# A change to a kernel

A Trainium2 kernel in raw Bass. Each change is traced through the code before it is run; then its result is given, and at the end why.

## The inputs

From the reference program:

~~~python
D_MODEL = 1024
BATCH = 1
SEQ = 1024
DEPTH = 2
CHUNK = 64
Q_BLOCK = 128
FOX_HEADS = 8
FOX_HEAD_DIM = 64
FOX_WIDTH = FOX_HEADS * FOX_HEAD_DIM
POOL_WINDOWS = (2, 4, 8, 16)
POOL_GROUPS = len(POOL_WINDOWS)
POOL_WIDTH = D_MODEL - FOX_WIDTH
POOL_GROUP_DIM = POOL_WIDTH // POOL_GROUPS
EVEN_IN_WIDTH = 3 * FOX_WIDTH + FOX_HEADS + POOL_WIDTH
LRU_WIDTH = D_MODEL
LRU_HEADS = 4
LRU_HEAD_DIM = LRU_WIDTH // LRU_HEADS
CONV_WIDTH = 4
LRU_C = 8.0
D_FF = -(-8 * D_MODEL // (3 * 256)) * 256
RMS_EPS = 1e-6
DEPTH_2 = 1
MLSTM_HEADS = 4
MLSTM_WIDTH = D_MODEL
MLSTM_HEAD_DIM = MLSTM_WIDTH // MLSTM_HEADS
MLSTM_CHUNK = 128
S5_WIDTH = D_MODEL // 2
S5_GROUP = 16
S5_GROUPS = S5_WIDTH // S5_GROUP
S5_STATE = 64
DT_MIN = 0.001
DT_MAX = 0.1
N_BRANCHES = 2
NORM_EPS = 1e-6
IN_TOTAL = 3 * MLSTM_WIDTH + 2 * MLSTM_HEADS + 2 * S5_WIDTH + N_BRANCHES * D_MODEL
_first_inputs = second_inputs
_narrow_inputs = second_inputs
_drawn_inputs = setup_inputs
def setup_inputs(seed=0):
    out = dict(first_inputs(seed))
    for name, value in second_inputs(seed + 1).items():
        if name != "x":
            out[name + "_2"] = value
    return out
def setup_inputs(seed=0):
    import zlib
    import numpy as np
    out = dict(_drawn_inputs(seed))
    spreads = {}
    factors = {'od_b_a': 22.238, 'od_b_x': 8.0, 'b_i_2': 3.681, 'b_glu_2': 2.885}
    for name, (base, spread) in spreads.items():
        noise = np.random.default_rng([zlib.crc32(name.encode()), seed]).standard_normal(out[name].shape)
        drawn = base * np.exp(spread * noise) if base else spread * noise
        out[name] = __import__('jax').numpy.asarray(drawn.astype(out[name].dtype))
    for name, factor in factors.items():
        out[name] = (out[name] * factor).astype(out[name].dtype)
    return out
~~~

## The kernel

This version passes the check below. Parts that the changes do not touch are left out, as marked.

~~~python
import concourse.bass as bass
from concourse import mybir
import numpy as np
F32 = mybir.dt.float32
F32R = mybir.dt.float32r
BF16 = mybir.dt.bfloat16
ACT = mybir.ActivationFunctionType
ALU = mybir.AluOpType
P = 128
S = 1024
D = 1024
HALF = 512
KT = D // P
# ... lines 14 to 135 left out
    def before(self, name, j, i=0):
# ... lines 137 to 158 left out
def block_program(nc, A, out_x):
# ... lines 160 to 207 left out
    def pair(b):
        return ps[:, 2 * b:2 * b + 2, :].rearrange("p b n -> p (b n)")
# ... lines 210 to 225 left out
    part_dram = nc.dram_tensor("part_dram", [KT, P, S], F32, kind="Internal").ap()
    gains_dram = nc.dram_tensor("gains_dram", [len(GAINS), S], F32, kind="Internal").ap()
    gains_stored, gains_turned, gains_copied = (sem(f"gains_{n}") for n in ("stored", "turned", "copied"))
    g_dram = nc.dram_tensor("g_dram", [KT, P, S], F32, kind="Internal").ap()
# ... lines 230 to 240 left out
    def chunks_once(sp, name, i, first=0, last=None):
        for j in range(first, len(stream.body[name]) if last is None else last):
            parts = stream.body[name][j]
            s, before = stream.slot(name, j), stream.before(name, j, i)
            if before is not None:
                sp.wait_ge(split, before)
            for w, kt, n, r0, rstep, c0, cstep, at in parts:
                rows = bass.ds(r0 + rstep * i, kt * P) if rstep else slice(r0, r0 + kt * P)
                cols = bass.ds(c0 + cstep * i, n) if cstep else slice(c0, c0 + n)
                sp.dma_start(raw[s][:, at:at + kt * n].rearrange("p (k n) -> p k n", k=kt),
                             w[rows, cols].rearrange("(k p) n -> p k n", p=P)).then_inc(loaded[s], 32 // len(parts))
    def load_chunks(sp, name, first=0, last=None):
        if stream.count[name] == 1:
            chunks_once(sp, name, 0, first, last)
        else:
            with sp.Fori(0, stream.count[name]) as i:
                chunks_once(sp, name, i)
# ... lines 258 to 279 left out
    def columns(pe, s, bank, r_hi, r_lo, kt=KT, at=0, step=P, ready=None, part=None):
        for k in range(*(part or (0, kt))):
            if ready is not None:
                n = len(ready)
                pe.wait_ge(ready[k % n][0], ready[k % n][1] + k // n + 1)
# ... lines 285 to 296 left out
    def boundary(tag, post, pre, out=None, free=(), room=(), seam=None, at=(57856, 70144, 74240, 8192, 12288)):
# ... lines 298 to 308 left out
        totals = dict(x0=48 if post else 16, x1=48 if post else 16, x2=32 if post else 0, gain=(17 if adds else 16) if post else 0, tile_done=KT - 1 if post else KT, y_tiled=n_post if adds else 0,
# ... lines 310 to 337 left out
        def sp(e):
# ... lines 339 to 468 left out
        def pe(e):
# ... lines 470 to 483 left out
            def ready(c):
# ... lines 485 to 524 left out
            for k in range(KT):
# ... lines 526 to 528 left out
                for c in range(2):
                    if k == 0:
                        ready(c)
# ... lines 532 to 536 left out
            ready(2)
# ... lines 538 to 584 left out
                e.tensor_tensor(Y[:, i, :], Y[:, i, :], pair(out["pair"](i)), ALU.add).then_inc(q["y_tiled"], 1)
# ... lines 586 to 673 left out
        return dict(sp=sp, act=act, pe=pe, pool=pool, dve=dve, tmp_free=done)
    def gain_rows():
# ... lines 676 to 686 left out
        return dict(pe=pe, act=act)
    def fox(tmp_free):
# ... lines 689 to 737 left out
        def sp(e):
# ... lines 739 to 745 left out
        def pool(e):
            for s, v in tmp_free:
# ... lines 748 to 913 left out
        def act(e):
            a = steps_of(e, "act")
            for s, v in tmp_free:
# ... lines 917 to 998 left out
        def dve(e):
            o = dve_steps(e)
            bias = par[0:8, COLUMN["row_bias"]:COLUMN["row_bias"] + 1]
            for s, v in tmp_free:
# ... lines 1003 to 1075 left out
        out = dict(adds=False, work=out_pass, pair=tile_pair, last=(multiplied, stream.number(N, 18 + KT + 4)),
                   splits=lambda e: split_chunks(e, N, 18 + KT))
        return dict(sp=sp, pool=pool, pe=pe, act=act, dve=dve, out=out, free=attended + [(cat_ready, KT)])
    def ffn(l, tmp_free, slot_free):
# ... lines 1080 to 1082 left out
        f_hi, f_lo, th, a, f = (f_hi0, f_hi1), (f_lo0, f_lo1), (th0, th1), (a0, a1), (f0, f1)
# ... lines 1084 to 1131 left out
        def act_block(e, b, par_, name, at, i):
            for t in range(2):
                e.wait_ge(multiplied, stream.number(name, at + 2 * t, i))
                e.wait_ge(*gated(b - 1, t))
                e.activation(th[t][:, :], pair(2 * t), ACT.Tanh, scale=0.5).then_inc(tanh_done, 1)
                e.wait_ge(*f_full(b, t))
                e.activation(f_hi[par_][:, t, :], f[t][:, :], ACT.Copy).then_inc(f_hi_done, 1)
        def dve_block(e, b, par_, name, at, i):
            for t in range(2):
                e.wait_ge(tanh_done, 2 * b + t + 1)
                e.scalar_tensor_tensor(a[t][:, :], th[t][:, :], 1.0, pair(2 * t), ALU.add, ALU.mult).then_inc(f_dve, 1)
# ... lines 1143 to 1156 left out
        def sp(e):
# ... lines 1158 to 1173 left out
        def act(e):
            for s, v in tmp_free:
# ... lines 1176 to 1183 left out
        def dve(e):
            for s, v in tmp_free:
# ... lines 1186 to 1196 left out
        out = dict(adds=True, work=pe_last, pair=tile_pair, last=(multiplied, stream.number(tail, 1)))
        return dict(sp=sp, pool=pool, pe=pe, act=act, dve=dve, out=out, free=[(y_added, KT * (B - l + FF_BLOCKS))])
    def prelude():
# ... lines 1200 to 1275 left out
        return dict(angles=angles, rotated=rotated, act=act)
    def lru(tmp_free):
# ... lines 1278 to 1281 left out
        names = ("x_read", "gate_sq", "gate_arg", "gate_tanh", "conv", "xc_hi", "xc_ready", "gates_read", "decay",
# ... lines 1283 to 1341 left out
        def act_in(e, j, name, i):
# ... lines 1343 to 1352 left out
            for t in range(2):
                e.wait_ge(s["gate_arg"], 2 * j + t + 1)
                e.activation(T[t][:, :], T[t][:, :], ACT.Tanh, scale=GELU_C).then_inc(s["gate_tanh"], 1)
        def act_chain(e, j, name, at, i):
            e.wait_ge(s["gate_tanh"], 2 * j + 2)
# ... lines 1358 to 1378 left out
        def dve_in(e, o, j):
# ... lines 1380 to 1393 left out
            for t in range(2):
                e.wait_ge(s["gate_tanh"], 2 * j + t + 1)
# ... lines 1396 to 1438 left out
        def sp(e):
# ... lines 1440 to 1442 left out
        def pool(e):
            split_chunks(e, first, SLOTS)
            for w, v in tmp_free:
# ... lines 1446 to 1449 left out
        def pe(e):
            pe_in(e, 0, first, 0, begun=3)
            pe_gates(e, 0, first, 4, 0)
            with e.Fori(0, L - 1) as i:
                pe_in(e, i + 1, loop, i)
                pe_out(e, i, loop, 4, i)
                pe_gates(e, i + 1, loop, 6, i, after_out=True)
            pe_in(e, L, end, 0)
            pe_gates(e, L, end, 4, 0)
            pe_out(e, L - 1, end, 5, 0)
        def act(e):
            for w, v in tmp_free:
                e.wait_ge(w, v)
            act_in(e, 0, first, 0)
            act_chain(e, 0, first, 4, 0)
            with e.Fori(0, L - 1) as i:
                e.wait_ge(s["out_ready"], 2 * i + 4)
                act_in(e, i + 1, loop, i)
                act_chain(e, i + 1, loop, 6, i)
            e.wait_ge(s["out_ready"], 2 * L + 2)
            act_in(e, L, end, 0)
            act_chain(e, L, end, 4, 0)
        def dve(e):
            o = dve_steps(e)
            for w, v in tmp_free:
                e.wait_ge(w, v)
            o(e.memset(xpad[:, :, 0:3], 0.0))
            dve_in(e, o, 0)
            dve_chain(e, o, 0)
            e.wait_ge(y_zeroed, 1)
            with e.Fori(0, L - 1) as i:
                o.enter(i, IN_STEPS + CHAIN_STEPS)
                dve_in(e, o, i + 1)
                dve_out(e, i, loop, 4, i)
                dve_chain(e, o, i + 1)
            o.leave(L - 1)
            dve_in(e, o, L)
            dve_chain(e, o, L, lambda a, b: dve_out(e, L - 1, end, 5, 0, a, b))
        out = dict(adds=True, work=pe_last, pair=tile_pair, last=(multiplied, stream.number(tail, 1)))
        return dict(sp=sp, pool=pool, pe=pe, act=act, dve=dve, out=out, free=[(s["out_ready"], 2 * LRU_HEADS + 2), (s["y_added"], 8 * L + KT)])
    def s5(tmp_free):
        KB = 1024
# ... lines 1492 to 1498 stand in the diff
        def put(name, shape, dt=F32):
            assert keep[name] + 4 * int(np.prod(shape[1:])) <= TMP_BYTES, name
            return nc.alloc_sbuf_tensor_at(f"s5_{name}", shape, dt, offset=tmp_at + keep[name])
        E, ub0, ub1, U8 = put("E", [P, STATE_TILES, 2, NC]), put("ub0", [P, LC, NC]), put("ub1", [P, LC, NC]), put("U8", [P, 4, 2, NC])
        Ca, turned, T = put("Ca", [P, 4, 2, LC, 32]), put("turned", [P, 4, HALF]), put("T", [P, 4, 256])
        w, t, s, dec = put("w", [P, 4, HALF]), put("t", [P, 2, S]), put("s", [P, 2, 4, 136]), put("dec", [P, 4, NC])
        Kp, pw, mag8 = put("Kp", [P, 11 * 32]), put("pw", [P, 2, STATE_TILES, LC + 1]), put("mag8", [P, STATE_TILES])
        Gs0, Gs1, gates = put("Gs0", [P, S]), put("Gs1", [P, S]), put("gates", [8, S])
        ub, Gs = (ub0, ub1), (Gs0, Gs1)
        def quarter(name, m, n, shape, dt=F32):
            return nc.alloc_sbuf_tensor_at(name, shape, dt, offset=y_at + (m * S5_TILES + n) * S * 4)
        aB, tmp_b = quarter("s5_aB", 0, 2, [P, 2, 2, LC, 32]), quarter("s5_tmp_b", 0, 3, [P, 2, LC, 32])
        bn, cn = quarter("s5_bn", 1, 2, [P, STATE_TILES, 2, 32]), quarter("s5_cn", 1, 3, [P, STATE_TILES, 2, 32])
# ... lines 1512 to 1520 stand in the diff
        chunk = {n: j for j, n in enumerate(S5_CHUNKS)}
        evacuated = {n: j + 1 for j, n in enumerate(("u0", "u1", "gt", "g0", "Ta0", "g1", "Tb0", "K0", "g2", "g3", "Ta1", "g4", "Tb1", "g5", "K1",
                                                     "u2", "Ta2", "g6", "Tb2", "g7", "K2", "u3", "Ta3", "Tb3", "K3"))}
        bank_of = {n: j % 2 for j, n in enumerate(("u0", "u1", "gt", "g0", "Ta0", "g1", "Tb0", "K0", "g2", "g3", "Ta1", "g4", "Tb1", "g5", "K1",
                                                   "u2", "Ta2", "g6", "Tb2", "g7", "K2", "u3", "Ta3", "z0", "Tb3", "z1", "K3", "z2", "z3"))}
        bank_of["z3"], bank_of["gt"] = 0, 2
        (evac, maps_loaded, maps_ready, ca_ready, aB_ready, transposed, k_done, u8_loaded, t_loaded, v_done, s_ready, out_done, yk_done, y_turned,
         y_dve, y_act, g_stored0, g_stored1, z_tanh, z_done) = (sem(f"s5_{n}") for n in (
             "evac", "maps_loaded", "maps_ready", "ca_ready", "aB_ready", "transposed", "k_done", "u8_loaded", "t_loaded", "v_done", "s_ready",
             "out_done", "yk_done", "y_turned", "y_dve", "y_act", "g_stored0", "g_stored1", "z_tanh", "z_done"))
        part, glu_act, glu_dve = (sem(f"glu_{n}") for n in ("part", "act", "dve"))
        def y_full(c):
            return y_dve, 4 * c + 1
        def y_arg(c):
            return y_dve, 4 * c + 2
        def y_gelu(c):
            return y_dve, 4 * c + 3
        def ys_ready(c):
            return y_dve, 4 * c + 4
        def y_squared(c):
            return y_act, 3 * c + 1
        def y_tanh(c):
            return y_act, 3 * c + 2
# ... lines 1544 to 1552 stand in the diff
            return glu_dve, (2, 4, 8, 11)[n]
# ... lines 1554 to 1560 stand in the diff
        def sp(e):
            for w_, v in tmp_free:
                e.wait_ge(w_, v)
            e.dma_start(bn[:, :, :, :], A["s5_b"]).then_inc(maps_loaded, 16)
            e.dma_start(cn[:, :, :, :], A["s5_c"]).then_inc(maps_loaded, 16)
            load_chunks(e, N, 4)
        def pool(e):
            o = steps_of(e, "pool")
            def powers_of_b(c, a):
                n = 4 * c + 2 * a
                if c + a:
                    e.wait_ge(transposed, 2 * c + a)
                pr, pi = (pw[:, x, n:n + 2, 0:LC].rearrange("p n (d u) -> p n d u", u=1).broadcast_to([P, 2, LC, 32]) for x in range(2))
                br, bi = (bn[:, n:n + 2, x, :].rearrange("p n (o u) -> p n o u", o=1).broadcast_to([P, 2, LC, 32]) for x in range(2))
                o.step(e.tensor_tensor(aB[:, :, 0, :, :], pr, br, ALU.mult))
                m = o.step(e.tensor_tensor(tmp_b[:, :, :, :], pi, bi, ALU.mult))
                o.after(m)
                m = o.step(e.tensor_tensor(aB[:, :, 0, :, :], aB[:, :, 0, :, :], tmp_b[:, :, :, :], ALU.subtract))
                o.step(e.tensor_tensor(aB[:, :, 1, :, :], pr, bi, ALU.mult))
                o.after(m)
                o(e.tensor_tensor(tmp_b[:, :, :, :], pi, br, ALU.mult))
                e.tensor_tensor(aB[:, :, 1, :, :], aB[:, :, 1, :, :], tmp_b[:, :, :, :], ALU.add).then_inc(aB_ready, 1)
                e.wait_ge(aB_ready, 2 * c + a + 1)
            def splits(*names):
                for name in names:
                    split_chunks(e, N, chunk[name], chunk[name] + 1)
            splits("g0")
            e.wait_ge(maps_ready, 1)
            powers_of_b(0, 0)
            splits("g1")
            powers_of_b(0, 1)
            splits("g2", "g3")
            powers_of_b(1, 0)
            splits("g4")
            powers_of_b(1, 1)
            splits("g5", "u2")
            powers_of_b(2, 0)
            splits("g6")
            powers_of_b(2, 1)
            splits("g7", "u3")
            powers_of_b(3, 0)
            splits("z0")
            powers_of_b(3, 1)
            splits("z1", "z2", "z3", "glu0", "glu1", "wb0", "wb1", "wb2", "wb3")
        def pe(e):
# ... lines 1606 to 1642 left out
            def outputs(c):
# ... lines 1644 to 1653 left out
                ins.then_inc(out_done, 1)
# ... lines 1655 to 1688 left out
            turn_back(1)
            kernels(2, "Tb2")
            gemm("u3", after("g7"))
            turns(3, 0, "K2")
            gemm("z0", after("u3"))
            outputs(2)
            turns(3, 1, "Ta3")
            gemm("z1", (z_done, 1))
            inputs(3)
            turn_back(2)
            kernels(3, "Tb3")
            gemm("z2", (z_done, 2))
            outputs(3)
            gemm("z3", after("K3"))
            turn_back(3)
            e.wait_ge(*ys_ready(2))
            e.wait_ge(z_done, 3)
            glu(0, 1, 0, 3)
            e.wait_ge(s_ready, 7)
            glu(1, 2, 0, 3)
            e.wait_ge(*ys_ready(3))
            glu(0, 1, 3, 4).then_inc(part, 1)
            glu(1, 2, 3, 4).then_inc(multiplied, 1)
            e.wait_ge(z_done, 4)
            glu(2, 0, 0, 4).then_inc(part, 1)
            e.wait_ge(*y_full(3))
            glu(3, 3, 0, 4).then_inc(multiplied, 1)
            for k in range(4):
                e.wait_ge(*yo_ready(k))
                for n in range(4):
                    j, h = chunk["wb0"] + n // 2, n % 2
                    if k == 0:
                        e.wait_ge(split, stream.number(N, j))
                        e.wait_ge(*th_done((2, 0, 1, 3)[n]))
                    ins = columns(e, stream.slot(N, j), n, yo_hi, yo_lo, kt=4, at=h * P, step=256, part=(k, k + 1))
                    if k == 3:
                        ins.then_inc(multiplied if h else out_part, 1)
            for i in range(2, 4):
                j = chunk["wb0"] + i
                e.wait_ge(split, stream.number(N, j))
                for h in range(2):
                    n = 2 * i + h
# ... lines 1731 to 1737 stand in the diff
        def act(e):
            a = steps_of(e, "act")
            for w_, v in tmp_free:
                e.wait_ge(w_, v)
            def u_out(c):
                e.wait_ge(multiplied, numbered(f"u{c}"))
                if c >= 2:
                    e.wait_ge(*y_full(c - 1 - 1))
                e.activation(ub[c % 2][:, :, :], pair(bank_of[f"u{c}"]).rearrange("p (k j) -> p j k", j=LC), ACT.Copy).then_inc(evac, 1)
            def taps(c):
                e.wait_ge(evac, evacuated[f"u{c}"])
                if c:
                    e.wait_ge(out_done, c)
                for st in range(4):
                    for d in range(4):
                        e.dma_start(U8[32 * d:32 * d + 32, st, :, :],
                                    ub[c % 2][32 * st:32 * st + 32, 3 - d:LC:4, :]).then_inc(u8_loaded, 16)
            def gate(i):
                e.wait_ge(multiplied, numbered(f"g{i}"))
                if i >= 2:
                    e.wait_ge(g_stored[i % 2], 16 * (i // 2))
                e.activation(Gs[i % 2][:, :], pair(bank_of[f"g{i}"]), ACT.Tanh, scale=0.5).then_inc(evac, 1)
                e.wait_ge(evac, evacuated[f"g{i}"])
                e.dma_start(g_dram[i, :, :], Gs[i % 2][:, :]).then_inc(g_stored[i % 2], 16)
            def turned_out(c, b):
                name = f"T{'ab'[b]}{c}"
                e.wait_ge(transposed, 2 * c + b + 1)
                if c and b == 0:
                    e.wait_ge(v_done, c)
                e.activation(turned[:, 2 * b:2 * b + 2, :].rearrange("p n x -> p (n x)"), pair(bank_of[name]), ACT.Copy).then_inc(evac, 1)
            def kernels_out(c):
                e.wait_ge(k_done, c + 1)
                if c:
                    e.wait_ge(t_loaded, 256 * c)
                e.activation(Kp[:, 96:352], ps[:, 2 * bank_of[f"K{c}"], 0:256], ACT.Copy).then_inc(evac, 1)
                e.wait_ge(evac, evacuated[f"K{c}"])
                if c:
                    e.wait_ge(out_done, c)
                for st in range(4):
                    for d in range(4):
                        e.dma_start(T[32 * d:32 * d + 32, st, :], Kp[32 * st:32 * st + 32, 32 * d:32 * d + 256]).then_inc(t_loaded, 16)
            def yk_out(c):
                e.wait_ge(out_done, c + 1)
# ... lines 1781 to 1795 left out
            def z_out(n):
                e.wait_ge(multiplied, numbered(f"z{n}"))
                if n < 2:
                    e.wait_ge(g_stored[n], 64)
                else:
                    e.wait_ge(s_ready, 8)
                e.activation(tz[n][:, :], pair(bank_of[f"z{n}"]), ACT.Tanh, scale=0.5).then_inc(z_tanh, 1)
# ... lines 1803 to 1815 left out
            gate(4)
            yk_out(0)
            taps(1)
            turned_out(1, 1)
            gate(5)
            kernels_out(1)
            squared(0)
            u_out(2)
            turned_out(2, 0)
            tanh(0)
            gate(6)
            hi(0)
            yk_out(1)
            taps(2)
            turned_out(2, 1)
            gate(7)
            kernels_out(2)
            squared(1)
            u_out(3)
            turned_out(3, 0)
            tanh(1)
            z_out(0)
            hi(1)
            yk_out(2)
            taps(3)
            turned_out(3, 1)
            z_out(1)
            kernels_out(3)
            squared(2)
            tanh(2)
            hi(2)
            z_out(2)
            yk_out(3)
            z_out(3)
            squared(3)
            tanh(3)
            hi(3)
            def gate_tanh(n, bank):
                if n % 2:
                    e.wait_ge(multiplied, stream.number(N, chunk["glu0"] + n // 2))
                else:
                    e.wait_ge(part, n // 2 + 1)
                e.activation(th[:, n, :], pair(bank), ACT.Tanh, scale=0.5, bias=half_bias[:, 16 + n:17 + n]).then_inc(glu_act, 1)
# ... lines 1859 to 1878 stand in the diff
            a(e.activation(f_abs[:, :], f_abs[:, :], ACT.Exp, scale=-1.0))
            a.step(e.activation(f_abs[:, :], f_abs[:, :], ACT.Ln, bias=one_col[0:4, :]))
            for n in range(KT):
                if n == KT - 1:
                    e.wait_ge(rows_ready, 1)
# ... lines 1884 to 1893 stand in the diff
            o = dve_steps(e)
            for w_, v in tmp_free:
                e.wait_ge(w_, v)
            o.step(e.memset(Kp[:, 0:96], 0.0))
            o.step(e.memset(s[:, :, :, 0:1], 0.0))
            o.step(e.memset(pw[:, 0, :, 0:1], 1.0))
            o.step(e.memset(pw[:, 1, :, 0:1], 0.0))
            e.wait_ge(maps_loaded, 32)
            def over(ap, n):
                return ap.rearrange("p (s o) -> p s o", o=1).broadcast_to([P, STATE_TILES, n])
            x = [t[:, 0, k * 512:(k + 1) * 512].rearrange("p (s n) -> p s n", n=32) for k in range(2)] + \
                [t[:, 1, k * 512:(k + 1) * 512].rearrange("p (s n) -> p s n", n=32) for k in range(2)]
            for k, (qc, z) in enumerate(((q_re, 0), (q_im, 1), (q_re, 1), (q_im, 0))):
                o.step(e.tensor_tensor(x[k], over(qc[:, :], 32), bn[:, :, z, :], ALU.mult))
            o(e.tensor_scalar(cn[:, :, 1, :], cn[:, :, 1, :], -1.0, None, ALU.mult))
            o.step(e.tensor_tensor(bn[:, :, 0, :], x[0], x[1], ALU.subtract))
            o(e.tensor_tensor(bn[:, :, 1, :], x[2], x[3], ALU.add))
            power = [[pw[:, z, :, k:k + 1].rearrange("p s o -> p (s o)") for k in range(LC + 1)] for z in range(2)]
            o.step(e.tensor_tensor(power[0][1], mag[:, :], rot_re[:, 0, :], ALU.mult))
            o(e.tensor_tensor(power[1][1], mag[:, :], rot_im[:, 0, :], ALU.mult))
            v = [w[:, k, 0:STATE_TILES] for k in range(4)]
            for k in range(2, LC + 1):
                for z, (m, n) in enumerate(((0, 0), (1, 1), (0, 1), (1, 0))):
                    a = o.step(e.tensor_tensor(v[z], power[m][1], power[n][k - 1], ALU.mult))
                o.after(a)
                o.step(e.tensor_tensor(power[0][k], v[0], v[1], ALU.subtract))
                o(e.tensor_tensor(power[1][k], v[2], v[3], ALU.add))
            e.tensor_tensor(mag8[:, :], mag[:, :], mag[:, :], ALU.mult).then_inc(maps_ready, 1)
            e.wait_ge(maps_ready, 1)
            o(e.tensor_tensor(mag8[:, :], mag8[:, :], mag8[:, :], ALU.mult))
            o(e.tensor_tensor(mag8[:, :], mag8[:, :], mag8[:, :], ALU.mult))
            def powers_of_c(c):
                if c:
                    e.wait_ge(out_done, c)
                n = 4 * c
                pr, pi = (pw[:, z, n:n + 4, 1:LC + 1].rearrange("p n (d u) -> p n d u", u=1).broadcast_to([P, 4, LC, 32]) for z in range(2))
                cr, ci = (cn[:, n:n + 4, z, :].rearrange("p n (o u) -> p n o u", o=1).broadcast_to([P, 4, LC, 32]) for z in range(2))
                v0, v1 = (w[:, 2 * z:2 * z + 2, :].rearrange("p a b -> p (a b)").rearrange("p (n d u) -> p n d u", n=4, u=32) for z in range(2))
                o.step(e.tensor_tensor(Ca[:, :, 0, :, :], cr, pr, ALU.mult))
                a = o.step(e.tensor_tensor(v0, ci, pi, ALU.mult))
                o.step(e.tensor_tensor(Ca[:, :, 1, :, :], ci, pr, ALU.mult))
                d = o.step(e.tensor_tensor(v1, cr, pi, ALU.mult))
                o.after(a)
# ... lines 1937 to 1959 left out
            def scan(c):
# ... lines 1961 to 1963 left out
                if c:
                    e.wait_ge(out_done, c)
# ... lines 1966 to 1993 left out
            def z_gate(n):
                e.wait_ge(z_tanh, n + 1)
                e.scalar_tensor_tensor(tz[n][:, :], tz[n][:, :], 1.0, pair(bank_of[f"z{n}"]), ALU.add, ALU.mult).then_inc(z_done, 1)
# ... lines 1997 to 2008 left out
                o.step(e.tensor_tensor(re_up, re_up, a, ALU.subtract))
                o(e.tensor_tensor(im_up, im_up, b, ALU.add))
            rotate(0)
            scan(0)
            for c in range(1, 4):
                powers_of_c(c)
                whole(c - 1)
                if c == 3:
                    z_gate(1)
                rotate(c)
                scan(c)
                argument(c - 1)
                gelu(c - 1)
                if c == 2:
                    z_gate(0)
            def joined(n):
                o(e.tensor_tensor(y[n][:, :], f32(ys_hi[:, n, :]), f32(ys_lo[:, n, :]), ALU.add))
            def out_full(n):
                e.wait_ge(*th_done(n))
                e.scalar_tensor_tensor(th[:, n, :], th[:, n, :], 1.0, y[n][:, :], ALU.add, ALU.mult).then_inc(glu_dve, 1)
                e.wait_ge(*gated(n))
                e.tensor_tensor(tz[n][:, :], tz[n][:, :], th[:, n, :], ALU.mult).then_inc(glu_dve, 1)
            def out_low(n):
                e.wait_ge(*hi_done(n))
                e.scalar_tensor_tensor(yo_lo[:, n, :], tz[n][:, :], 0.25, f32(yo_hi[:, n, :]), ALU.mult, ALU.subtract).then_inc(glu_dve, 1)
            z_gate(2)
            e.wait_ge(*ys_ready(1))
            joined(0)
            joined(1)
            whole(3)
            z_gate(3)
            argument(3)
            gelu(3)
            e.wait_ge(*ys_ready(3))
            e.wait_ge(z_done, 4)
            out_full(0)
            out_full(1)
            joined(2)
            joined(3)
            out_low(0)
            out_low(1)
            out_full(2)
            out_low(2)
# ... lines 2052 to 2063 stand in the diff
            o.step(e.tensor_scalar(i_row[:, :], gates[0:4, :], col_i, None, ALU.add))
            parts(0)
            parts(1)
            e.wait_ge(f_moved, 16)
            o(e.tensor_scalar(f_min[:, :], f_row[:, :], col_f, 0.0, ALU.add, ALU.min))
            e.wait_ge(sem("act_order"), 6)
            o(e.tensor_tensor(f_min[:, :], f_min[:, :], f_abs[:, :], ALU.subtract))
            parts(2)
            parts(3)
            o(e.tensor_tensor_scan(sums[:, :], ones_rows[:, :], f_min[:, :], 0.0, ALU.mult, ALU.add))
            parts(4)
            o(e.tensor_tensor(i_row[:, :], i_row[:, :], sums[:, :], ALU.subtract))
            parts(5)
            o(e.tensor_tensor_scan(f_abs[:, :], ones_rows[:, :], i_row[:, :], FILL, ALU.mult, ALU.max))
            parts(6)
            o(e.tensor_scalar(neg_max[:, :], f_abs[:, :], -1.0, None, ALU.mult))
            e.scalar_tensor_tensor(neg_m[:, :], sums[:, :], -1.0, f_abs[:, :], ALU.mult, ALU.subtract).then_inc(rows_ready, 1)
            parts(7)
        return dict(sp=sp, pool=pool, pe=pe, act=act, dve=dve, part_stored=(stored, 16 * KT), rows_stored=(rows_stored, 32),
                    tmp_free=[(cols_ready, 1), (rows_stored, 32), (stored, 16 * KT)])
    def mlstm(tmp_free, rows_stored):
        two_tiles, X = 2 * S * 4, 3
        (xpad,) = carve(("ml_xpad", [P, 2, X + S], F32))
        u_at = two_tiles + 32
        u_at += (128 - tmp_at - u_at) % 512
        u_hi, u_lo, c_hi, c_lo, v_hi, v_lo, acc, so, negm_b, st_hi, st_lo, capped = carve(
            ("ml_u_hi", [P, 2, S], F32R), ("ml_u_lo", [P, 2, S], F32R), ("ml_c_hi", [P, 2, S], F32R),
            ("ml_c_lo", [P, 2, S], F32R), ("ml_v_hi", [P, KT, 256], F32R), ("ml_v_lo", [P, KT, 256], F32R), ("ml_acc", [P, 2, S], F32),
            ("ml_so", [P, 2, S], F32), ("ml_negm_b", [P, S], F32), ("ml_st_hi", [P, 2, HALF], F32R), ("ml_st_lo", [P, 2, HALF], F32R),
            ("ml_capped", [P, P], F32), keep=u_at)
        E, st, em = carve(("ml_E", [P, HALF], F32), ("ml_st", [P, HALF], F32), ("ml_em", [P, S], F32))
        (tz,) = carve(("ml_tz", [P, 2, S], F32))
        q, k_ = carve(("ml_q", [P, 2, S], F32), ("ml_k", [P, 2, S], F32), keep=u_at)
        out_hi, out_lo = carve(("ml_out_hi", [P, 2, S], F32R), ("ml_out_lo", [P, 2, S], F32R), keep=u_at)
        (c_full,) = carve(("ml_c_full", [P, 2, S], F32), keep=u_at + 5 * two_tiles)
        sq, rstd = so, negm_b
        (tc,) = carve(("ml_tc", [P, 2, S], F32), keep=u_at + 8 * two_tiles + S * 4)
        names = ("x_read", "u_hi", "u_ready", "conv", "c_tanh", "c_full", "c_hi", "c_ready", "o_read", "v_part", "v_hi", "v_ready",
                 "qk_part", "qk_read", "neg_loaded", "em_loaded", "em_ready", "capped", "E_ready", "scored", "st_full", "st_hi", "st_ready", "num_done",
                 "h_read", "gated", "squared", "summed", "rooted", "tz", "f_full", "out_hi", "out_ready", "out_part", "y_added")
        s = {n: sem(f"mlstm_{n}") for n in names}
        credits.extend([(s["y_added"], KT), (s["st_full"], 1)])
        N = "ml"
        pieces = [(hf, k, max(0, k * P - hf * HALF)) for hf in range(2) for k in range(4 * hf + 4)]
        M = len(pieces)
        diagonal = [m for m, (hf, k, off) in enumerate(pieces) if k * P >= hf * HALF]
        num_bank, den_bank = (2, 5), (4, 7)
        def sp(e):
            load_chunks(e, N)
        def pool(e):
            split_chunks(e, N)
        def pe(e):
            for w, v in tmp_free:
                e.wait_ge(w, v)
            def scores(j, m):
                hf, k, off = pieces[m]
                if m == 0:
                    e.wait_ge(s["qk_read"], 4 * j + 4)
                elif m >= 2:
                    e.wait_ge(s["st_full"], M * j + m)
                for d in range(2):
                    ins = e.matmul(ps[:, m % 2, 0:HALF - off], k_[:, d, k * P:(k + 1) * P], q[:, d, hf * HALF + off:(hf + 1) * HALF],
                                   start=d == 0, stop=d == 1)
                ins.then_inc(s["scored"], 1)
            def values(j, m):
                hf, k, off = pieces[m]
# ... lines 2130 to 2194 left out
        def act(e):
            for w, v in tmp_free + [rows_stored]:
                e.wait_ge(w, v)
            with e.Fori(0, MLSTM_HEADS) as j:
# ... lines 2199 to 2259 left out
                for t in range(2):
                    e.wait_ge(multiplied, stream.number(N, 6 + t, j))
                    e.activation(tz[:, t, :], pair(t), ACT.Tanh, scale=0.5).then_inc(s["tz"], 1)
# ... lines 2263 to 2265 left out
        def dve(e):
            o = dve_steps(e)
            for w, v in tmp_free:
                e.wait_ge(w, v)
            o(e.memset(Y[:, :, :], 0.0))
            with e.Fori(0, MLSTM_HEADS) as j:
# ... lines 2272 to 2355 left out
                for t in range(2):
# ... lines 2357 to 2359 left out
                    e.wait_ge(s["tz"], n + 1)
                    o(e.scalar_tensor_tensor(tz[:, t, :], tz[:, t, :], 1.0, pair(t), ALU.add, ALU.mult))
                    e.tensor_tensor(acc[:, t, :], acc[:, t, :], tz[:, t, :], ALU.mult).then_inc(s["f_full"], 1)
# ... lines 2363 to 2371 left out
            o.leave(MLSTM_HEADS)
        return dict(sp=sp, pool=pool, pe=pe, act=act, dve=dve, ready=[(s["y_added"], KT * (MLSTM_HEADS + 1))])
    def merge(ready, part_stored):
        m_hi, m_lo, tg0, tg1, part0, part1 = carve(("m_hi", [P, KT, S], F32R), ("m_lo", [P, KT, S], F32R), *[(f"merge_{n}", [P, S], F32) for n in ("tg0", "tg1", "part0", "part1")])
        tg, part = (tg0, tg1), (part0, part1)
        part_loaded, g_read, full, hi_done, m_ready = (
            sem(f"merge_{n}") for n in ("part_loaded", "g_read", "full", "hi", "m_ready"))
        credits.extend([(g_read, 4), (m_ready, 2), (full, 2)])
        G, O = "merge", "final_out"
        def sp(e):
            load_chunks(e, G)
            load_chunks(e, O)
        def pool(e):
            split_chunks(e, G)
            split_chunks(e, O, 0, KT)
        def pe(e):
            for w, v in ready:
                e.wait_ge(w, v)
            with e.Fori(0, 2) as i:
                for c in range(4):
                    e.wait_ge(split, stream.number(G, c, i))
                    e.wait_ge(g_read, 4 * i + c + 1)
                    columns(e, stream.slot(G, c), c, H_hi, H_lo).then_inc(multiplied, 1)
        def out_pass(e, h, freed):
            for n in range(KT):
                j = n if not h else KT - 3 + n
                k, s = j % KT, stream.slot(O, j)
                e.wait_ge(split, stream.number(O, j))
                if not h:
                    e.wait_ge(m_ready, k + 3)
                for i in range(4 * h, 4 * h + 4):
                    b = tile_pair(i)
                    if n == 0 and h:
                        freed(i)
                    elif n == 0:
                        e.wait_ge(g_read, 9 + b)
                    for c in range(2):
                        w, ts = slice(c * HALF, (c + 1) * HALF), slice(i * P, (i + 1) * P)
                        ins = product(e, ps[:, 2 * b + c, :], m_hi[:, k, ts], m_lo[:, k, ts], w_hi[s][:, w], w_lo[s][:, w], n == 0, n == KT - 1)
                    if n == KT - 1:
                        yield i, ins
                if h or n < KT - 3:
                    ins.then_inc(multiplied, 1)
        def tile_pair(i):
            return i % 4
        def act(e):
            for w, v in ready + [part_stored]:
                e.wait_ge(w, v)
            with e.Fori(0, 2) as i:
                for c in range(4):
                    n = 4 * i + c
                    e.wait_ge(full, n + 1)
                    e.dma_start(part[c % 2][:, :], part_dram[bass.ds(n, 1), :, :].rearrange("o p n -> p (o n)")).then_inc(part_loaded, 16)
                    e.wait_ge(multiplied, stream.number(G, c, i))
                    e.wait_ge(m_ready, n + 1)
                    e.activation(tg[c % 2][:, :], pair(c), ACT.Tanh, scale=0.5).then_inc(g_read, 1)
                    e.wait_ge(full, n + 3)
                    e.activation(tile(m_hi, n), tg[c % 2][:, :], ACT.Copy, scale=0.5).then_inc(hi_done, 1)
        def dve(e):
            o = dve_steps(e)
            for w, v in ready:
                e.wait_ge(w, v)
            with e.Fori(0, 2) as i:
                o.enter(i, 4)
                for c in range(4):
                    n = 4 * i + c
                    b = c % 2
                    e.wait_ge(g_read, n + 5)
                    o(e.scalar_tensor_tensor(tg[b][:, :], tg[b][:, :], 1.0, tile(Y, n), ALU.add, ALU.mult))
                    e.wait_ge(part_loaded, 16 * n + 16)
                    e.tensor_tensor(tg[b][:, :], tg[b][:, :], part[b][:, :], ALU.add).then_inc(full, 1)
                    e.wait_ge(hi_done, n + 1)
                    e.scalar_tensor_tensor(tile(m_lo, n), tg[b][:, :], 0.5, f32(tile(m_hi, n)), ALU.mult, ALU.subtract).then_inc(m_ready, 1)
                e.wait_ge(m_ready, 4 * i + 6)
            o.leave(2)
        out = dict(adds=False, work=out_pass, pair=tile_pair, last=(multiplied, stream.number(O, KT + 4)), splits=lambda e: split_chunks(e, O, KT))
        return dict(sp=sp, pool=pool, pe=pe, act=act, dve=dve, out=out, free=[(m_ready, KT + 2)])
    def constants(e):
        o = steps_of(e, "pool")
        o.step(e.memset(ident[:, :], 0.0))
        o.step(e.memset(causal_b[:, :], 0.0))
        o.step(e.memset(cap[:, :], 0.0))
        o.step(e.memset(eps_col[:, :], EPS))
        o.step(e.memset(one_col[:, :], 1.0))
        o.step(e.memset(ones[:, :], 1.0))
        o.step(e.memset(up_to[:, :], 1.0))
        o.after(o.n)
        o(e.affine_select(out=ident[:, :], in_=ident[:, :], compare_op=ALU.not_equal, fill=1.0, base=0, pattern=[[-1, P]], channel_multiplier=1))
        o(e.affine_select(out=causal_b[:, :], in_=causal_b[:, :], compare_op=ALU.is_ge, fill=FILL, base=0, pattern=[[-1, P]], channel_multiplier=1))
        o(e.affine_select(out=cap[:, :], in_=cap[:, :], compare_op=ALU.is_ge, fill=FILL, base=0, pattern=[[1, P]], channel_multiplier=-1))
        o(e.affine_select(out=up_to[:, :], in_=up_to[:, :], compare_op=ALU.is_ge, fill=0.0, base=31, pattern=[[32, 4]], channel_multiplier=-1))
        o(e.tensor_copy(ones_r[:, :], ones[:, :]))
        e.tensor_copy(ident_b[:, :], ident[:, :]).then_inc(consts, 1)
# ... lines 2465 to 2468 left out
    fx = fox(b0["tmp_free"] + [(gains_stored, 16)])
    b1 = boundary("b1", "mix_post0", "ffn_pre0", fx["out"], fx["free"], seam=("ffn0_first", 0))
    f0 = ffn(0, b1["tmp_free"], fx["free"])
    b2 = boundary("b2", "ffn_post0", "mix_pre1", f0["out"], f0["free"], seam=("lru_first", 0))
    lr = lru(b2["tmp_free"])
    b3 = boundary("b3", "mix_post1", "ffn_pre1", lr["out"], lr["free"], lr["free"], ("ffn1_first", 0))
    f1 = ffn(1, b3["tmp_free"], [])
    b4 = boundary("b4", "ffn_post1", "norm_pre", f1["out"], f1["free"], seam=("s5", 0))
    s5_ = s5(b4["tmp_free"])
    ml = mlstm(s5_["tmp_free"], s5_["rows_stored"])
    mg = merge(ml["ready"], s5_["part_stored"])
# ... lines 2480 to 2485 left out
    with nc.Block() as block:
        @block.sync
        def _(e):
# ... lines 2489 to 2491 left out
            run(e, "sp")
# ... lines 2493 to 2560 left out
~~~

## The check

Each version is built for the chip and then run in the instruction-level simulator with its race detector on. The run must end, and the outputs must be finite and agree with the reference within bounds. A version can fail by a data race, a semaphore race, a deadlock, NaN or inf, wrong values, a read of memory that it has not written, or a refusal by the build. The simulator fills memory that was never written with NaN and refuses most reads of bytes that still belong to an earlier tile.

## Change 1, to the kernel above

~~~diff
--- before.py
+++ after.py
@@ -1492,7 +1492,7 @@
         keep = {"E": 0, "ub0": 16 * KB, "ub1": 20 * KB, "U8": 24 * KB, "Ca": 28 * KB, "turned": 36 * KB, "T": 44 * KB, "w": 48 * KB,
                 "t": 56 * KB, "s": 64 * KB, "dec": 68 * KB + 256, "Kp": 70 * KB + 256, "pw": 71 * KB + 640, "mag8": 72 * KB + 768,
                 "Gs0": 72 * KB + 864, "Gs1": 76 * KB + 864, "gates": 80 * KB + 864,
-                "yo_hi": 0, "yo_lo": 16 * KB, "th": 32 * KB, "y0": 12 * KB, "y1": 8 * KB, "y2": 56 * KB, "y3": 60 * KB, "Gw0": 64 * KB, "Gw1": 68 * KB,
+                "yo_hi": 0, "yo_lo": 16 * KB, "th": 32 * KB, "y0": 12 * KB, "y1": 8 * KB, "y2": 56 * KB, "y3": 60 * KB, "Gw0": 64 * KB, "Gw1": 68 * KB, "Gw2": 72 * KB + 864, "Gw3": 76 * KB + 864,
                 "tz0": 72 * KB + 864, "tz1": 76 * KB + 864, "tz2": 48 * KB, "tz3": 52 * KB,
                 "f_abs": 32 * KB, "f_min": 36 * KB, "i_row": 40 * KB, "sums": 44 * KB, "neg_max": 48 * KB, "neg_m": 52 * KB, "ones_rows": 56 * KB,
                 "f_row": 60 * KB}
@@ -1512,9 +1512,9 @@
         ys_hi = nc.alloc_sbuf_tensor_at("ys_hi", [P, S5_TILES, S], F32R, offset=y_at)
         ys_lo = nc.alloc_sbuf_tensor_at("ys_lo", [P, S5_TILES, S], F32R, offset=y_at + S5_TILES * S * 4)
         yo_hi, yo_lo, th = put("yo_hi", [P, 4, S], F32R), put("yo_lo", [P, 4, S], F32R), put("th", [P, 4, S])
-        y0, y1, y2, y3, Gw0, Gw1 = (put(n, [P, S]) for n in ("y0", "y1", "y2", "y3", "Gw0", "Gw1"))
+        y0, y1, y2, y3, Gw0, Gw1, Gw2, Gw3 = (put(n, [P, S]) for n in ("y0", "y1", "y2", "y3", "Gw0", "Gw1", "Gw2", "Gw3"))
         tz0, tz1, tz2, tz3 = (put(f"tz{n}", [P, S]) for n in range(4))
-        y, Gw, tz = (y0, y1, y2, y3), (Gw0, Gw1), (tz0, tz1, tz2, tz3)
+        y, Gw, tz = (y0, y1, y2, y3), (Gw0, Gw1, Gw2, Gw3), (tz0, tz1, tz2, tz3)
         f_abs, f_min, i_row, sums, neg_max, neg_m, ones_rows, f_row = (
             put(n, [4, S]) for n in ("f_abs", "f_min", "i_row", "sums", "neg_max", "neg_m", "ones_rows", "f_row"))
         N = "s5"
@@ -1544,9 +1544,9 @@
         def y_hi(c):
             return y_act, 3 * c + 3
         def th_done(n):
-            return glu_act, (1, 2, 5, 7)[n]
+            return glu_act, (1, 2, 5, 6)[n]
         def hi_done(n):
-            return glu_act, (3, 4, 6, 8)[n]
+            return glu_act, (3, 4, 7, 8)[n]
         def gated(n):
             return glu_dve, (1, 3, 7, 10)[n]
         def full(n):
@@ -1554,7 +1554,8 @@
         def yo_ready(n):
             return glu_dve, (5, 6, 9, 12)[n]
         g_loaded0, g_loaded1, out_part, parted, stored = (sem(f"s5_out_{n}") for n in ("g_loaded0", "g_loaded1", "out_part", "parted", "stored"))
-        g_stored, g_loaded = (g_stored0, g_stored1), (g_loaded0, g_loaded1)
+        g_stored, g_loaded = (g_stored0, g_stored1), (g_loaded0, g_loaded1, maps_loaded, z_tanh)
+        g_loads = [b + 16 for b in (0, 0, 32, 4)]
         f_moved, rows_ready, rows_stored, i_turned, cols_ready = (sem(f"ml_{n}") for n in ("f_moved", "rows_ready", "rows_stored", "i_turned", "cols_ready"))
         def numbered(name):
             return stream.number(N, chunk[name])
@@ -1731,7 +1732,7 @@
                     e.wait_ge(parted, n - 3)
                     columns(e, stream.slot(N, j), n % 4, yo_hi, yo_lo, kt=4, at=h * P, step=256).then_inc(multiplied if h else out_part, 1)
             e.wait_ge(rows_ready, 1)
-            e.wait_ge(parted, 8)
+            e.wait_ge(parted, 5)
             for k in range(KT):
                 ins = e.transpose(ps[:, 0, k * 4:(k + 1) * 4], i_row[:, k * P:(k + 1) * P], ident[0:4, 0:4])
             ins.then_inc(i_turned, 1)
@@ -1859,20 +1860,26 @@
             def out_hi(n):
                 e.wait_ge(*full(n))
                 e.activation(yo_hi[:, n, :], tz[n][:, :], ACT.Copy, scale=0.25).then_inc(glu_act, 1)
+            def load_gate(n):
+                e.dma_start(Gw[n % 4][:, :], g_dram[n, :, :]).then_inc(g_loaded[n % 4], 16)
+            e.wait_ge(g_stored[0], 64)
+            e.wait_ge(g_stored[1], 64)
+            e.wait_ge(out_done, 4)
+            load_gate(0)
+            load_gate(1)
             gate_tanh(0, 1)
             gate_tanh(1, 2)
             out_hi(0)
             out_hi(1)
             gate_tanh(2, 0)
+            gate_tanh(3, 3)
             out_hi(2)
-            gate_tanh(3, 3)
             out_hi(3)
+            e.wait_ge(*yo_ready(1))
+            load_gate(2)
+            load_gate(3)
             e.wait_ge(*yo_ready(3))
-            e.wait_ge(g_stored[0], 64)
-            e.wait_ge(g_stored[1], 64)
             e.dma_start(f_row[:, :], gates[4:8, :]).then_inc(f_moved, 16)
-            for n in range(2):
-                e.dma_start(Gw[n][:, :], g_dram[n, :, :]).then_inc(g_loaded[n], 16)
             bias = par[0:4, COLUMN["row_bias"] + 2:COLUMN["row_bias"] + 3]
             e.wait_ge(f_moved, 16)
             a(e.activation(f_abs[:, :], f_row[:, :], ACT.Abs, bias=bias))
@@ -1884,10 +1891,10 @@
                     e.dma_start(rows_dram[8:12, :], neg_max[:, :]).then_inc(rows_stored, 16)
                     e.dma_start(rows_dram[12:16, :], neg_m[:, :]).then_inc(rows_stored, 16)
                 e.wait_ge(parted, n + 1)
-                e.dma_start(part_dram[n, :, :], Gw[n % 2][:, :]).then_inc(stored, 16)
-                if n + 2 < KT:
-                    e.wait_ge(stored, 16 * (n + 1))
-                    e.dma_start(Gw[n % 2][:, :], g_dram[n + 2, :, :]).then_inc(g_loaded[n % 2], 16)
+                e.dma_start(part_dram[n, :, :], Gw[n % 4][:, :]).then_inc(stored, 16)
+                if 1 <= n < 5:
+                    e.wait_ge(stored, 16 * n)
+                    load_gate(n + 3)
             e.wait_ge(i_turned, 1)
             e.activation(gate_cols[:, :, :].rearrange("p k h -> p (k h)"), ps[:, 0, 0:4 * KT], ACT.Copy).then_inc(cols_ready, 1)
         def dve(e):
@@ -2052,12 +2059,12 @@
             out_full(3)
             out_low(3)
             def parts(n):
-                e.wait_ge(g_loaded[n % 2], 16 * (n // 2 + 1))
+                e.wait_ge(g_loaded[n % 4], g_loads[n % 4] + 16 * (n // 4))
                 if n % 2:
                     e.wait_ge(multiplied, stream.number(N, chunk["wb0"] + n // 2))
                 else:
                     e.wait_ge(out_part, n // 2 + 1)
-                e.scalar_tensor_tensor(Gw[n % 2][:, :], Gw[n % 2][:, :], 1.0, pair(n % 4), ALU.add, ALU.mult).then_inc(parted, 1)
+                e.scalar_tensor_tensor(Gw[n % 4][:, :], Gw[n % 4][:, :], 1.0, pair(n % 4), ALU.add, ALU.mult).then_inc(parted, 1)
             col_i, col_f = (par[0:4, COLUMN["row_bias"] + n:COLUMN["row_bias"] + n + 1] for n in (1, 2))
             e.wait_ge(*yo_ready(3))
             o.step(e.memset(ones_rows[:, :], 1.0))
~~~

### Trace

1. The diff, hunk by hunk.
 - `keep`: adds "Gw2" at 72 KB + 864 and "Gw3" at 76 KB + 864, the offsets of tz0/Gs0 and tz1/Gs1.
 - Allocations: `Gw` becomes a tuple of four [P, S] F32 tiles.
 - `th_done` becomes (1, 2, 5, 6) and `hi_done` (3, 4, 7, 8), both counted on `glu_act`.
 - `g_loaded` becomes (g_loaded0, g_loaded1, maps_loaded, z_tanh), with `g_loads` = [16, 16, 48, 20].
 - PE: the wait before the transposes into bank 0 goes from `parted` 8 to 5.
 - ACT: gates 0 and 1 load before the GLU tanhs, gates 2 and 3 after `yo_ready(1)`; `gate_tanh(3, 3)` moves ahead of `out_hi(2)`.
 - ACT loop: stores come from `Gw[n % 4]`; for n = 1..4 it waits for `stored` 16·n and loads gate n + 3.
 - DVE `parts`: new indices and wait values.

2. Space for Gw2 and Gw3. Gw3 ends at 80 KB + 864, where "gates" begins, as tz1 does. mag8 is [P, 16], 64 bytes from 72 KB + 768, so it ends at 72 KB + 832, below Gw2. No new bytes are claimed at the top.

3. `glu_act` order. ACT now increments for tanh 0, tanh 1, hi 0, hi 1, tanh 2, tanh 3, hi 2, hi 3, which is 1 to 8. Both tables match. PE uses `th_done((2, 0, 1, 3)[n])` for banks 0 to 3, and pair 3 is read by `gate_tanh(3, 3)` at count 6, so the table follows the move.

4. Can the moved `gate_tanh(3, 3)` deadlock? It waits for `multiplied` from `glu(3, 3, 0, 4)`, for which PE needs z_done 4 and `y_full(3)`. Neither needs out_hi(2). It writes th[3] at 44..48 KB, the old T; PE's last T reads belong to `outputs(3)`, before the GLU products in PE's order, and the Trainium skill states that matmuls start and complete in program order. The tanh's own wait closes this.

5. Early load of Gw0 and Gw1. Gw0 covers 64..68 KB (s). Gw1 covers 68..72 KB: the tail of s, dec, Kp and the first 384 bytes of pw. ACT waits `out_done` 4, and had already passed it in `yk_out(3)`; it also passed `s_ready` 8 in `z_out(2)`. The states and taps were consumed by `outputs(3)`. Pool and DVE reads of pw feed aB_ready and Ca for group 3, which PE consumes before that. The body of scan and the waits inside `outputs` are left out, so dec rests on `s_ready` 8 being counted by the last scans. The source, g_dram, is covered by both `g_stored` waits at 64 (four stores each).

6. Load of Gw2 and Gw3 over tz0 and tz1. `yo_ready(1)` is `glu_dve` 6. DVE counts out_full(0) 1, 2; out_full(1) 3, 4; out_low(0) 5; out_low(1) 6. The ACT reads in out_hi(0) and out_hi(1) are awaited by `hi_done` within those out_low calls. All readers of tz0 and tz1 are finished at 6.

7. Reused semaphores. maps_loaded stood at 32 after two map loads, so load 2 gives 48 and load 6 gives 64. z_tanh stood at 4, so load 3 gives 20 and load 7 gives 36. `parts(2)`, (6), (3), (7) wait for 48, 64, 20, 36. The older waits, maps_loaded 32 and z_tanh 1..4, precede `glu_dve` 6 in DVE's program, so the DMA increments come after them. The Trainium skill does advise a dedicated DMA semaphore that is 0 at first DMA use; z_tanh at 4 departs from that, though its count still reaches 20 only when all 16 arrive. No value can be met early here.

8. PE's `parted` 5. `parts(4)` reads pair(0) and makes the fifth increment. The transposes write only `ps[:, 0, ...]`, half of pair 0. parts(5) to (7) use pairs 1 to 3, so bank 0 is free at 5.

9. The ACT loop, run by hand.
 - n = 0: `parted` ≥ 1, store 0 is issued from Gw0. No wait on `stored`.
 - n = 1: `parted` ≥ 2, store 1 is issued from Gw1 with +16 on the same `stored`. Then `e.wait_ge(stored, 16 * n)` is a wait for 16, followed by `load_gate(4)` writing Gw0.
 - n = 2: store 2 is issued, the wait is for 32 while 48 are outstanding in all, then load 5 into Gw1.
 - n = 4: store 4 is issued, the wait is for 64 of 80, then load 7 into Gw3.
 - n = 5..7: stores only.

10. Does `stored` ≥ 16 at n = 1 prove that store 0 has read Gw0? Both stores were issued with no wait on `stored` between them. Store 1 can supply all or part of the 16. The Trainium skill states that two DMAs in flight sharing one semaphore can let a wait pass before the earlier one has landed, and that completion is not FIFO per issuing engine. Being on one ACT queue therefore gives no order.

11. Could another line close it? The wait `parted` ≥ 2 precedes store 1 and speaks only of DVE. The f_moved and rows_stored semaphores count other DMAs. DVE's `parts(4)` waits g_loaded0 ≥ 32, which concerns the load and not the store. The removed form waited for 16·(n + 1) with exactly n + 1 stores issued, so every increment had to be in; the new form leaves the newest store out of the count yet already in flight. The printed gate stores use one semaphore per parity for this situation, whereas `stored` stays single.

12. Consequence. The wait can be met by different increments, the increments of stores 0 and 1. Behind it, load 4 writes Gw0, which store 0 reads, likely a DRAM/SBUF conflict that follows from the same wait. It recurs at n = 2, 3 and 4.

13. Remaining places. `parts(4)` finds g_loaded0 at 32 only after load 4, which is issued after parts(0) passed 16, so that semaphore is exact. The final `(stored, 16 * KT)` counts all eight stores. Progress: load 4 needs only parts 0 and 1, and the stores drain, so no cycle appears.

14. Weighing. Space, counts, bank 0 and the reused semaphores hold on the printed lines. The `stored` wait with one more store in flight does not, and it arises in every run at n = 1. The forecast is a semaphore race on `stored`, with the overwritten Gw tile as the data race behind it if reported that way.

Verdict before the run: it fails with a semaphore race (chance of passing: 10 in 100).

### Result

The version failed with a semaphore race.

~~~text
SemaphoreRace: Activation (I-13790) waits for semaphore $205 s5_out_stored >= 16, which can be met by Activation (I-13786) (incremented it to 16) and also by Activation (I-13788) (incremented it to 32): on hardware the wait may pass after either.
~~~

## Trying a fix

Step 10 found this fault. I-13790 is the ACT wait `stored` >= 16 at n = 1; I-13786 and I-13788 are stores 0 and 1, whose increments reach 16 and 32. Waiting before store n leaves only the counted stores issued, without waiting for the newest one.

~~~diff
--- before.py
+++ after.py
@@ -1892,8 +1892,8 @@
                     e.dma_start(rows_dram[12:16, :], neg_m[:, :]).then_inc(rows_stored, 16)
                 e.wait_ge(parted, n + 1)
-                e.dma_start(part_dram[n, :, :], Gw[n % 4][:, :]).then_inc(stored, 16)
                 if 1 <= n < 5:
                     e.wait_ge(stored, 16 * n)
                     load_gate(n + 3)
+                e.dma_start(part_dram[n, :, :], Gw[n % 4][:, :]).then_inc(stored, 16)
             e.wait_ge(i_turned, 1)
             e.activation(gate_cols[:, :, :].rearrange("p k h -> p (k h)"), ps[:, 0, 0:4 * KT], ACT.Copy).then_inc(cols_ready, 1)
~~~

At n = 1 to 4 exactly n stores are issued when `stored` >= 16 * n is tested, so each increment is counted and store n follows the wait. Loads stay behind `parted` >= n + 1, so their semaphore counts remain exact, and no wait depends on the store moved down. No space is added. The remaining risk is a hidden conflict over the early Gw0 and Gw1 loads, whose former readers are partly in left-out lines. Chance of passing: 88 in 100.

The patched version passed the check.

The run confirms that the `stored` race is gone and that no hidden conflict shows. The patched version was not run on a chip. The patch cures the fault: each wait on `stored` in the loop counts exactly the stores issued. It gives up the overlap of store n with store n - 1 for n = 1 to 4. The forecast's "no wait depends on the store moved down" is false: the next trip's wait on `stored` (for n = 1 to 3) and the final `16 * KT` count that store.

## Why change 1 failed

The deciding rule is in the Trainium skill's DMA page: with two DMAs in flight on one semaphore, a wait can pass before the earlier has landed. Before the change, `16 * (n + 1)` asked for every store issued so far.

The trace in hindsight. The verdict before the run was right, and steps 9 and 10 decided it. Step 10's "gives no order" is too broad: within one ring the load's write would come after the store's read. Step 12's "a DRAM/SBUF conflict" is false: store 0 writes `part_dram` and load 4 reads `g_dram`, so the shared bytes are Gw0, in SBUF alone. Step 5 rested on left-out parts of `scan` and `outputs`. Step 7's doubt about z_tanh remains for a chip: the patched version still waits for 20 and 36, while the DMA page asks for a dedicated semaphore, 0 at first DMA use, and multiples of 16; a simulator pass does not settle that. For the check, the patched version settles the reused bytes, bank 0 and the tanh order.

To carry over. When a DMA wait is relaxed to allow a newer transfer in flight, count every increment issued on that semaphore before the wait. If more is due than is awaited, and the extra increments are not ordered after the counted ones, the wait identifies no transfer: place it before the newer transfer is issued, or give the transfers in flight separate semaphores.
